# A change to a kernel

A Trainium2 kernel in Tile for eight cores. Each change is traced through the code before it is run; then its result is given, and at the end why.

## The inputs

From the reference program:

~~~python
D_MODEL = 2048
BATCH = 1
SEQ = 512
DEPTH = 1
D_SSD = D_MODEL // 2
D_ATT = D_MODEL // 4
D_SC = D_MODEL // 4
D_MIX = D_SSD + D_ATT + D_SC
SSD_HEAD_DIM = 64
SSD_HEADS = D_SSD // SSD_HEAD_DIM
SSD_GROUPS = 2
SSD_HEADS_PER_GROUP = SSD_HEADS // SSD_GROUPS
SSD_STATE = 128
SSD_CONV = 4
SSD_CHUNK = 128
SSD_CONV_DIM = D_SSD + 2 * SSD_GROUPS * SSD_STATE
ATT_HEAD_DIM = 64
ATT_HEADS = D_ATT // ATT_HEAD_DIM
IDX_HEADS = 8
IDX_DIM = 64
TOPK_MAX = 256
Q_BLOCK = 128
REL_BUCKETS = 32
REL_MAX_DIST = 128
SC_GROUPS = 8
SC_CONV = 3
D_FF = 5632
FFN_CONV = 3
NORM_EPS = 1e-6
IN_SIZES = (D_SSD, SSD_CONV_DIM, SSD_HEADS,
            D_ATT, D_ATT, D_ATT,
            IDX_HEADS * IDX_DIM, IDX_DIM, IDX_HEADS,
            D_SC, D_SC, D_SC)
D_IN_PROJ = (D_SSD + SSD_CONV_DIM + SSD_HEADS + 3 * D_ATT
             + IDX_HEADS * IDX_DIM + IDX_DIM + IDX_HEADS + 3 * D_SC)
kernel_name = "hybrid_ssd_dsa_shortconv_block"
~~~

The reference program's inputs, by name, type and shape, before any split over the cores:

~~~text
x: bfloat16 [1, 512, 2048]
norm_mix: bfloat16 [1, 2048]
w_in: bfloat16 [1, 2048, 6232]
ssd_conv_w: bfloat16 [1, 4, 1536]
ssd_conv_b: bfloat16 [1, 1536]
ssd_dt_bias: bfloat16 [1, 16]
ssd_a_log: bfloat16 [1, 16]
ssd_d: bfloat16 [1, 16]
ssd_norm: bfloat16 [1, 1024]
att_q_norm: bfloat16 [1, 64]
att_k_norm: bfloat16 [1, 64]
rel_bias: bfloat16 [32, 8]
sc_conv_w: bfloat16 [1, 3, 512]
w_out: bfloat16 [1, 2048, 2048]
norm_ffn: bfloat16 [1, 2048]
ffn_w_gate: bfloat16 [1, 2048, 5632]
ffn_w_up: bfloat16 [1, 2048, 5632]
ffn_conv_w: bfloat16 [1, 3, 5632]
ffn_w_down: bfloat16 [1, 5632, 2048]
~~~

## The kernel

This version passes the check below. Parts that the changes do not touch are left out, as marked.

~~~python
import contextlib
import math
import ml_dtypes
import numpy as np
import concourse.bass as bass
import concourse.tile as tile
from concourse import mybir
BF = mybir.dt.bfloat16
F32 = mybir.dt.float32
ACTF = mybir.ActivationFunctionType
ALU = mybir.AluOpType
AX = mybir.AxisListType
# ... lines 13 to 15 left out
NEG = -1e30
O_Z, O_XS, O_B, O_C, O_DT = 0, 1024, 2048, 2304, 2560
O_Q, O_K, O_V, O_QI, O_KI, O_W = 2576, 3088, 3600, 4112, 4624, 4688
O_SB, O_SC, O_SH = 4696, 5208, 5720
def input_shard_spec():
    return {
# ... lines 22 to 26 left out
        "sc_conv_w": (None, None, ALL),
# ... lines 28 to 37 left out
        np.log(np.maximum(n, 16).astype(np.float32) / np.float32(16)) / np.float32(math.log(8.0)) * np.float32(16)
    ).astype(np.int32)
    return np.where(n < 16, n, np.minimum(large, 31))
def _bf(a):
    return np.ascontiguousarray(a, dtype=np.float32).astype(ml_dtypes.bfloat16)
def _constants(nc):
    c = {}
    p = np.arange(128)
    wide = np.zeros((128, 816), np.float32)
    wide[:, 0:128] = np.eye(128)
    wide[:, 128:256] = (p[:, None] <= p[None, :])
    wide[:, 256:384] = (p[:, None] // 64 == p[None, :] // 64) / 64.0
    wide[:, 384:512] = 1.0
    wide[:96, 512:560] = (np.arange(96)[:, None] % 48 == np.arange(48)[None, :])
    wide[:, 560:688] = np.eye(128)[::-1]
    wide[:, 688:816] = np.eye(128) * NEG
    c["bfc"] = nc.inline_tensor(_bf(wide), name="c_bf")
    m2 = np.zeros((128, 129), np.float32)
    m2[:, 0:128] = (p[:, None] % 64 == p[None, :] % 64)
    m2[:, 128] = EPS
    c["m2"] = nc.inline_tensor(m2, name="c_m2")
    f = np.zeros((128, 136), np.float32)
    f[:, 0:128] = (p[:, None] <= p[None, :])
    for r in range(96):
        for h in range(8):
            f[r, 128 + h] = float(h % 2 == r // 48)
    c["f32c"] = nc.inline_tensor(f, name="c_f32")
    f = np.zeros((10, 128 * 3 + 10), np.float32)
    f[0:4, 0:128] = 1.0 / 512
    f[4:8, 128:256] = 1.0 / 512
    f[0:8, 256:384] = 1.0 / 2048
    f[:, 384:394] = np.eye(10)
    c["gm"] = nc.inline_tensor(f, name="c_gm")
    oh = np.zeros((32, 512), np.float32)
    dist = 511 - np.arange(512)
    oh[_bucket(dist), np.arange(512)] = 1.0
    c["onehot"] = nc.inline_tensor(_bf(oh), name="c_onehot")
    m = np.zeros((8, 48, 512), np.float32)
    for core in range(8):
        for b in range(3):
            for i in range(16):
                q = 128 * (b + 1) + 16 * core + i
                m[core, b * 16 + i, q + 1:] = NEG
    c["cmask"] = nc.inline_tensor(_bf(m.reshape(8 * 48, 512)), name="c_cmask")
    return c
def kernel(tc, ins, outs):
    nc = tc.nc
    con = _constants(nc)
    pid = nc.sync.partition_id()
    grp = pid // 4
    grp_pe = nc.tensor.partition_id() // 4
    V, S, G, T = nc.vector, nc.scalar, nc.gpsimd, nc.tensor
    stack = contextlib.ExitStack()
    P = stack.enter_context(tc.sbuf_pool(name="persist", bufs=1))
    psum = stack.enter_context(tc.psum_pool(name="psum", bufs=1))
    x = ins["x"][0]
    win = ins["w_in"][0].rearrange("(k p) c -> p k c", p=128)
    info = {
        False: mybir.DependencyInfo(mybir.DependencyClass.NoSync, mybir.DependencyReason.DATA),
        True: mybir.DependencyInfo(mybir.DependencyClass.Sync, mybir.DependencyReason.DATA),
    }
    def after(later, *earlier, sync=False):
        for e in earlier:
            tc.add_manual_dep(later.ins, e.ins.name, info[sync], reason="order")
        return later
    dma = nc.sync.dma_start
    bulk = []
    def load(out, in_, gate=None):
        d = dma(out=out, in_=in_)
        if len(bulk) >= 3:
            after(d, bulk[-3], sync=True)
        if gate is not None:
            after(d, gate, sync=True)
        bulk.append(d)
        return d
    bfc = P.tile([128, 816], BF, name="bfc")
    m2c = P.tile([128, 129], F32, name="m2c")
    f32c = P.tile([128, 136], F32, name="f32c")
    gmc = P.tile([10, 394], F32, name="gmc")
    sm = P.tile([128, 21], BF, name="sm")
# ... lines 118 to 124 stand in the diff
    w5 = P.tile([128, 16, 128], BF, name="w5")
    wo = P.tile([128, 16, 256], BF, name="wo")
    x1T = P.tile([128, 2, 512], BF, name="x1T")
    ident, trib, blk, ones, dup48, flip, negI = (
        bfc[:, 0:128], bfc[:, 128:256], bfc[:, 256:384], bfc[:, 384:512], bfc[0:96, 512:560],
        bfc[:, 560:688], bfc[:, 688:816])
    epsc = m2c[:, 128:129]
    trif = f32c[:, 0:128]
    stack.enter_context(tc.manual_schedule(engines={mybir.EngineType.PE, mybir.EngineType.SP}))
    phase1 = contextlib.ExitStack()
    A = phase1.enter_context(tc.sbuf_pool(name="phase1", bufs=1))
    scratch = phase1.enter_context(tc.tile_pool(name="dram", bufs=1, space=bass.MemoryType.DRAM))
    NB = {"acc": 4, "s": 2, "t": 2}
    def bank(tag, shape, dt=F32):
        return psum.tile(shape, dt, tag=tag, bufs=NB[tag], name="ps_" + tag)
    def f2k(shape, name):
        return A.tile(shape, F32, name=name, tag="f2k", bufs=5)
    pre0 = S.preload_act_table_set("natural_log_exp_and_others")
    G.memset(sm[:], 0.0)
    G.memset(sm2[:], 0.0)
    hT = A.tile([128, 2, 8, 512], BF, name="hT")
    qir = A.tile([72, 8, 48], BF, name="qir")
    bcr = A.tile([128, 4, 512], BF, name="bcr")
    mkr = A.tile([128, 3, 512], BF, name="mkr")
# ... lines 149 to 166 stand in the diff
    sem = list(cc.sems)
    def send(n, out, in_, wait=True, acquire=None, **kw):
        cc.remote_dma_broadcast_einops(out, in_, remote_sem=sem[n], **kw)
        if wait:
            cc.wait_inc(sem[n], 16, acquire=[acquire if acquire is not None else out])
    def wload(name, cols, gate=None):
        w = A.tile([128, 16, sum(n for _, n in cols)], BF, name=name, tag="w", bufs=3)
        o = 0
        for off, n in cols:
            load(w[:, :, o:o + n], win[:, :, off if isinstance(off, slice) else bass.ds(off, n)], gate=gate)
# ... lines 177 to 191 stand in the diff
        V.scalar_tensor_tensor(hh[:, cs], xo[:, cs], rst[:], gB[:, cs], ALU.mult, ALU.mult)
        tph = bank("t", [128, 4, 128], BF)
        for j in range(4):
            T.transpose(tph[:, j, :], hh[:, 512 * q + 128 * j:512 * q + 128 * j + 128], ident)
        hv = hS[:, q].rearrange("p (h j) t -> p h j t", h=2)
# ... lines 197 to 203 stand in the diff
    dtb = A.tile([128, 2], BF, name="dtb")
    alog = A.tile([128, 2], BF, name="alog")
# ... lines 206 to 232 stand in the diff
    wX = wload("wX", [(O_XS + pid * 128, 128)])
    wZ = wload("wZ", [(O_Z + pid * 128, 128)])
    wS = wload("wS", [(O_SB + pid * 64, 64), (O_SC + pid * 64, 64)])
    xc = A.tile([128, 4, 256], BF, name="xc")
    load(xc[:], x[:, bass.ds(pid * 256, 256)].rearrange("(b p) c -> p b c", p=128))
    dma(out=sm2[:, 0:2], in_=ins["norm_ffn"][0].rearrange("(t p) -> p t", p=128))
    fv = ins["ffn_conv_w"][0].rearrange("t c -> c t")
    for i in range(3):
        dma(out=sm2[:, 2 + i:17 + i:3], in_=fv[0:640, i].rearrange("(j p) -> p j", p=128))
    dma(out=sm2[0:64, 17:20], in_=fv[640:704, :])
    wout = ins["w_out"][0]
    for hf in range(2):
        load(wo[:, 4 * hf:4 * hf + 4, :], wout[512 * hf:512 * hf + 512, :].rearrange("(k p) c -> p k c", p=128))
    load(wo[0:64, 8:16, :], wout[1024:1536, :].rearrange("(k p) c -> p k c", p=64))
    load(wo[64:128, 8:16, :], wout[1536:2048, :].rearrange("(k p) c -> p k c", p=64))
    gw = ins["ffn_w_gate"][0].rearrange("(k p) c -> p k c", p=128)
    uw = ins["ffn_w_up"][0].rearrange("(k p) c -> p k c", p=128)
    for hf in range(8):
        ks = slice(2 * hf, 2 * hf + 2)
        load(wg[:, ks, :], gw[:, ks, 0:640])
        load(wu[:, ks, :], uw[:, ks, 0:640])
    for hf in range(2):
# ... lines 255 to 268 stand in the diff
    accQ = proj(wQ, 74)
# ... lines 270 to 276 stand in the diff
    kix = A.tile([64, 512], BF, name="kix")
    vT = A.tile([128, 512], BF, name="vT")
    S.copy(kix[:], accA[0:64])
    V.tensor_copy(vT[64:128, :], accA[64:128])
    dps = bank("s", [128, 4, 10])
    for b in range(4):
        T.transpose(dps[:, b, :], wdt[:, 128 * b:128 * b + 128], gmc[:, 384:394])
    dt = A.tile([128, 4, 2], F32, name="dt")
    t1 = A.tile([128, 4, 2], F32, name="t1")
    acol = A.tile([128, 2], F32, name="acol")
    V.tensor_tensor(dt[:], dps[:, :, 8:10], dtb[:, None, :].to_broadcast([128, 4, 2]), ALU.add)
    V.scalar_tensor_tensor(t1[:], dt[:], -1.0, dt[:], ALU.mult, ALU.min)
# ... lines 289 to 297 stand in the diff
    T.matmul(wps[:], lhsT=w2[64:72].rearrange("p d t -> p (d t)"), rhs=ident[64:72, 64:72], start=True, stop=True)
    w8 = A.tile([96, 4, 2], F32, name="w8")
    V.tensor_tensor(w8[:].rearrange("p j e -> p (j e)"), wps[:], f32c[0:96, 128:136], ALU.mult)
    wse = A.tile([96, 4], F32, name="wse")
# ... lines 302 to 308 stand in the diff
        if j % 2:
# ... lines 310 to 320 stand in the diff
    V.tensor_copy(sc[0:48, :], scp[:, 0:256])
    S.copy(sc[64:112, :], scp[:, 256:512])
    S.copy(sf[:], scp[:])
    bcs = A.tile([64, 512], BF, name="bcs")
    S.copy(bcs[:], accD[0:64])
    send(3, bcr[:], bcs[:], repeat="R (s i) f -> S (R i) s f", sizes={"s": 4, "i": 16})
    shs = A.tile([128, 512], BF, name="shs")
    S.copy(shs[64:128], accD[64:128])
    G.tensor_copy(smf[:], sm[:])
    G.tensor_copy(smf2[:], sm2[:])
    diag = A.tile([128, 15, 128], BF, name="diag")
    G.tensor_tensor(diag[:, 0:12, :], ident[:, None, :].to_broadcast([128, 12, 128]), sm[:, 0:12, None].to_broadcast([128, 12, 128]), ALU.mult)
    G.tensor_tensor(diag[:, 12:15, :], ident[:, None, :].to_broadcast([128, 3, 128]), sm[:, 18:21, None].to_broadcast([128, 3, 128]), ALU.mult)
    best = A.tile([128, 128], F32, name="best")
    for r in range(16):
        bs = best[0:112, 8 * r:8 * r + 8]
        V.max(bs, sc[0:112, :])
        if r < 15:
            V.match_replace(sc[0:112, :], bs, sc[0:112, :], -3e38)
    bB = A.tile([48, 128], F32, name="bB")
    V.tensor_copy(bB[:], best[64:112, :])
    mm_ = A.tile([48, 128], F32, name="mm_")
    V.tensor_tensor(mm_[:], best[0:48, :], bB[:, ::-1], ALU.max)
    thr = A.tile([48, 1], F32, name="thr")
    V.tensor_reduce(thr[:], mm_[:], AX.X, ALU.min)
    eq = A.tile([48, 512], BF, name="eq")
    cnt = A.tile([48, 1], F32, name="cnt")
    pre = f2k([48, 512], "pre")
    mk = A.tile([48, 512], BF, name="mk")
    V.tensor_scalar(eq[:], sf[:], thr[:], None, ALU.is_equal)
    V.tensor_scalar(mm_[:], mm_[:], thr[:], 0.0, ALU.is_equal, ALU.add, accum_out=cnt[:])
    V.tensor_tensor_scan(pre[:], eq[:], eq[:], 0.0, ALU.add, ALU.max)
    V.scalar_tensor_tensor(eq[:], pre[:], cnt[:], eq[:], ALU.is_le, ALU.mult)
    V.scalar_tensor_tensor(mk[:], sf[:], thr[:], eq[:], ALU.is_le, ALU.subtract)
    send(4, mkr[:], mk[:], repeat="R (b i) f -> S (R i) b f", sizes={"b": 3, "i": 16})
    aps = bank("s", [128, 4, 2])
    T.matmul(aps[:].rearrange("p c h -> p (c h)"), lhsT=trif, rhs=da[:].rearrange("p c h -> p (c h)"), start=True, stop=True)
    acs = A.tile([128, 4, 2], F32, name="acs")
# ... lines 359 to 366 stand in the diff
        for c in range(4):
            T.matmul(ab[:, 128 * c:128 * c + 128], lhsT=dab[:, 2 * c + h, :], rhs=trif, start=True, stop=True)
        exps.append(S.activation(Eh[:, h, :], ab[:], ACTF.Exp))
        sg = f2k([128, 512], "sg")
        for c in range(4):
            S.activation(sg[:, 128 * c:128 * c + 128], ab[:, 128 * c:128 * c + 128], ACTF.Relu, bias=acs[:, c, h:h + 1], scale=-1.0)
        exps.append(S.activation(Lh[:, h, :], sg[:], ACTF.Exp, scale=-1.0))
    ecol = A.tile([128, 2, 4], F32, name="ecol")
    G.tensor_copy(ecol[:], Eh[:].rearrange("p h (c l) -> p h c l", c=4)[:, :, :, 127])
# ... lines 376 to 381 stand in the diff
    S.activation(qr[:], qps[:], ACTF.Ln, bias=epsc)
    exps.append(S.activation(qr[:], qr[:], ACTF.Exp, scale=-0.5))
# ... lines 384 to 390 stand in the diff
    G.tensor_tensor(qn[:], qc[0:64], qr[0:64], ALU.mult)
    G.tensor_tensor(kn[:], qc[64:128], qr[64:128], ALU.mult)
    silus = []
    def conv_silu(j, src, name):
        acc = bank("acc", [128, 512])
        for i, d in enumerate((0, 1, 2, 3)):
            T.matmul(acc[:, d:512], lhsT=diag[:, 4 * j + 3 - d, :], rhs=src(512 - d), start=(i == 0), stop=(i == 3))
        o = A.tile([128, 512], BF, name=name)
# ... lines 399 to 407 stand in the diff
    accZ = proj(wZ, 128)
# ... lines 409 to 435 stand in the diff
    cbm = A.tile([128, 4, 128], BF, name="cbm")
    V.tensor_tensor(cbm[:], cbp[:], trib[:, None, :].to_broadcast([128, 4, 128]), ALU.mult)
    tb = bank("t", [128, 4, 128], BF)
    for c in range(3):
        T.transpose(tb[:, c, :], BT[:, 128 * c:128 * c + 128], ident)
    Bt = A.tile([128, 3, 128], BF, name="Bt")
    S.copy(Bt[:], tb[:, 0:3, :])
    tx = bank("t", [128, 4, 128], BF)
    for c in range(4):
        T.transpose(tx[:, c, :], XT[:, 128 * c:128 * c + 128], ident)
    xdt = A.tile([128, 8, 64], BF, name="xdt")
    V.tensor_tensor(xdt[:], tx[:].rearrange("p c (h d) -> p (c h) d", h=2), dt[:].rearrange("p c h -> p (c h)")[:, :, None].to_broadcast([128, 8, 64]), ALU.mult)
    xdd = A.tile([128, 4, 2, 64], BF, name="xdd")
    Lv = Lh[:].rearrange("p h (c l) -> p h c l", c=4)
    Gh = A.tile([128, 2, 512], BF, name="Gh")
    for h in range(2):
        G.tensor_tensor(Eh[:, h, :], CT[:], Eh[:, h, :], ALU.mult)
# ... lines 453 to 458 stand in the diff
    hst = A.tile([128, 3, 128], F32, name="hst")
    hbf = A.tile([128, 3, 128], BF, name="hbf")
    V.tensor_copy(hst[:, 0, :], stp[:, 0, :])
    for c in (1, 2):
        for h in range(2):
# ... lines 464 to 469 stand in the diff
        for c in range(4):
            ts = slice(128 * c, 128 * c + 128)
            T.matmul(yps[hs, ts], lhsT=xdt[:, 2 * c + h, :], rhs=Gh[:, h, ts], start=True, stop=(c == 0))
            if c:
                T.matmul(yps[hs, ts], lhsT=hbf[:, c - 1, hs], rhs=Ch[:, h, ts], start=False, stop=True)
    yf = f2k([128, 512], "yf")
    V.scalar_tensor_tensor(yf[:], XT[:], smf[:, 15:16], yps[:], ALU.mult, ALU.add)
    V.tensor_tensor(yf[:], yf[:], zs[:], ALU.mult)
    ysq = A.tile([128, 512], BF, name="ysq")
    ysg = A.tile([128, 512], BF, name="ysg")
    V.tensor_scalar(ysg[:], yf[:], smf[:, 16:17], None, ALU.mult)
    S.activation(ysq[:], yf[:], ACTF.Square)
    send(5, ysr[:], ysg[:], repeat="R p f -> S p R f")
    ysp = bank("s", [1, 512])
    T.matmul(ysp[:], lhsT=ones[:, 0:1], rhs=ysq[:], start=True, stop=True)
# ... lines 485 to 510 stand in the diff
        V.tensor_reduce(nm[:], lp[:, :nk], AX.X, ALU.max, negate=True)
        pe = f2k([128, 512], "pe")
        sm_ = A.tile([128, 1], F32, name=f"sm{b}")
        after(S.activation(pe[:, :nk], lp[:, :nk], ACTF.Exp, bias=nm[:], accum_out=sm_[:]), pre1)
        V.reciprocal(sm_[:], sm_[:])
        pb = A.tile([128, 512], BF, name=f"pb{b % 2}")
        V.tensor_scalar(pb[:, :nk], pe[:, :nk], sm_[:], None, ALU.mult)
        tp = bank("t", [128, 4, 128], BF)
        for c in range(b + 1):
            T.transpose(tp[:, c, :], pb[:, 128 * c:128 * c + 128], ident)
# ... lines 521 to 531 stand in the diff
        rl = f2k([128, 512], "rl")
        rg = A.tile([128, 512], BF, name=f"rg{g}")
# ... lines 534 to 565 stand in the diff
    wd = B.tile([128, 44, 256], BF, name="wd")
    wdma = lambda out, in_: after(dma(out=out, in_=in_), s2i, sync=True)
    wdv = ins["ffn_w_down"][0].rearrange("(r c) n -> c r n", r=8)
    for j in range(5):
        wdma(out=wd[:, 8 * j:8 * j + 8, :], in_=wdv[128 * j:128 * j + 128, :, :])
    wd5 = ins["ffn_w_down"][0].rearrange("(r c) n -> r c n", r=8)
    for s_ in range(4):
        wdma(out=wd[:, 40 + s_, :], in_=wd5[:, 640 + 16 * s_:656 + 16 * s_, :])
    actr = [B.tile([128, 8, 512], BF, name=f"actr{j}") for j in range(5)]
    actr.append(B.tile([128, 4, 512], BF, name="actr5"))
    F = [B.tile([128, 8, 256], BF, name=f"F{b}") for b in range(4)]
# ... lines 577 to 585 stand in the diff
    r2 = B.tile([128, 512], F32, name="r2")
    def wsel(w, j):
        return lambda k: w[:, k, 128 * j:128 * j + 128]
    def gate_up(js):
        acc, todo = {}, []
        for j in js:
            if j < 5:
                acc[j] = (bank("acc", [128, 512]), bank("acc", [128, 512]))
                todo += [(acc[j][0], wsel(wg, j)), (acc[j][1], wsel(wu, j))]
            else:
# ... lines 596 to 613 stand in the diff
            ups = acc[j][1][0:n] if j < 5 else acc[j][0][64:128]
            gpad = gpads[j % 2]
            V.tensor_tensor(gpad[0:n, 2:514], gps, r2[0:n], ALU.mult)
            ga = B.tile([128, 512], F32, name=f"ga{j % 2}")
            fc = smf2[:, 2 + 3 * j:5 + 3 * j]
            V.tensor_scalar(ga[0:n], gpad[0:n, 0:512], fc[0:n, 0:1], None, ALU.mult)
            for i in (1, 2):
                V.scalar_tensor_tensor(ga[0:n], gpad[0:n, i:i + 512], fc[0:n, i:i + 1], ga[0:n], ALU.mult, ALU.add)
            gs = B.tile([128, 512], BF, name=f"gs{j % 2}")
            after(S.activation(gs[0:n], ga[0:n], ACTF.Silu), gate_up.r2exp)
            us = B.tile([128, 512], BF, name=f"us{j % 2}")
            V.tensor_tensor(us[0:n], ups, r2[128 - n:128], ALU.mult)
            ac = B.tile([128, 512], BF, name=f"ac{j % 3}")
            V.tensor_tensor(ac[0:n], us[0:n], gs[0:n], ALU.mult)
            if j < 5:
                cc.remote_dma_broadcast_einops(actr[j][:], ac[:], remote_sem=sem[j], repeat="R p f -> S p R f")
            else:
                cc.remote_dma_broadcast_einops(actr[j][:], ac[0:64], remote_sem=sem[j], repeat="R (s i) f -> S (R i) s f", sizes={"s": 4, "i": 16})
    gate_up((0, 1))
    for j in range(2, 6):
        gate_up((j,))
    for j in range(6):
        cc.wait_inc(sem[j], 16, acquire=[actr[j][:]])
    op = [bank("s" if b < 2 else "t", [128, 256]) for b in range(4)]
    out = outs[0][0]
    def down(b, js):
        bs = slice(128 * b, 128 * b + 128)
        for j in js:
            for r in range(8 if j < 5 else 4):
                T.matmul(op[b][:], lhsT=actr[j][:, r, bs], rhs=wd[:, 8 * j + r, :], start=(j == 0 and r == 0), stop=(j == 5 and r == 3))
                if j == 0 and r == 0:
                    for ct in range(2):
                        T.matmul(op[b][:, 128 * ct:128 * ct + 128], lhsT=x1T[:, ct, bs], rhs=ident, start=False, stop=False)
        if js[-1] == 5:
            fb = B.tile([128, 256], BF, name=f"fb{b}")
            (V.tensor_copy if b % 2 else S.copy)(fb[:], op[b][:])
            cc.remote_dma_broadcast_einops(F[b][:], fb[:], remote_sem=sem[6 + b], repeat="R p f -> S p R f")
    down(0, range(5))
    down(1, range(5))
    down(0, (5,))
    down(1, (5,))
    down(2, range(6))
    down(3, range(6))
    for b in range(4):
        cc.wait_inc(sem[6 + b], 16, acquire=[F[b][:]])
        dma(out=out[128 * b:128 * b + 128, :].rearrange("p (r c) -> p r c", r=8), in_=F[b][:])
    stack.close()
~~~

## The check

Each version is built for the chip and then run in the instruction-level simulator with its race detector on. The run must end, and the outputs must be finite and agree with the reference within bounds. A version can fail by a data race, a semaphore race, a deadlock, NaN or inf, wrong values, a read of memory that it has not written, or a refusal by the build. The simulator fills memory that was never written with NaN and refuses most reads of bytes that still belong to an earlier tile. Tile gives a tile its slot at its first write; tiles of one tag take their slots in the order in which the code first writes them, while other ready work may be reordered; a deadlock over slots is found when the kernel is built.

## Change 1, to the kernel above

~~~diff
--- before.py
+++ after.py
@@ -118,7 +118,7 @@
     smf = P.tile([128, 21], F32, name="smf")
     sm2 = P.tile([128, 20], BF, name="sm2")
     smf2 = P.tile([128, 20], F32, name="smf2")
-    x1g = P.tile([128, 8, 2, 512], BF, name="x1g")
+    x1g = P.tile([128, 2, 8, 512], BF, name="x1g")
     ss2r = P.tile([8, 512], F32, name="ss2r")
     wg = P.tile([128, 16, 640], BF, name="wg")
     wu = P.tile([128, 16, 640], BF, name="wu")
@@ -149,18 +149,24 @@
     ysr = A.tile([128, 8, 512], BF, name="ysr")
     ssr = A.tile([8, 512], F32, name="ssr")
     m2r = A.tile([128, 8, 512], BF, name="m2r")
-    xo = A.tile([128, 1024], BF, name="xo", tag="e2k", bufs=4)
-    gB = A.tile([128, 1024], BF, name="gB", tag="e2k", bufs=4)
+    def e4k(shape, dt, name):
+        return A.tile(shape, dt, name=name, tag="e4k", bufs=3)
+    xg = e4k([128, 2, 1024], BF, "xg")
+    xo, gB = xg[:, 0], xg[:, 1]
+    sh = e4k([128, 2, 1024], BF, "sh")
+    sq, hh = sh[:, 0], sh[:, 1]
     for h in range(2):
-        dma(out=xo[64 * h:64 * h + 64, :], in_=x[bass.ds(pid * 64, 64), 1024 * h:1024 * h + 1024])
+        dma(out=xo[64 * h:64 * h + 64].rearrange("t (q c) -> t q c", q=2),
+            in_=x[bass.ds(pid * 64, 64), :].rearrange("t (q h c) -> t h q c", q=2, h=2)[:, h])
     dma(out=m2c[:], in_=con["m2"][:, :])
     for h in range(2):
-        dma(out=gB[64 * h:64 * h + 64, :], in_=ins["norm_mix"][0:1, 1024 * h:1024 * h + 1024].to_broadcast([64, 1024]))
+        dma(out=gB[64 * h:64 * h + 64].rearrange("t (q c) -> t q c", q=2),
+            in_=ins["norm_mix"][0:1, :].rearrange("o (q h c) -> o h q c", q=2, h=2)[:, h].to_broadcast([64, 2, 512]))
     dma(out=bfc[:, 0:128], in_=con["bfc"][:, 0:128])
     cc = tc.collective(
         replica_groups=GROUPS,
         shared_outs=[hT[:], qir[:], bcr[:], mkr[:], ysr[:], ssr[:], m2r[:], x1g[:], ss2r[:]],
-        sems=11,
+        sems=14,
     )
     cstack = contextlib.ExitStack()
     cc = cstack.enter_context(cc)
@@ -177,15 +183,13 @@
             o += n
         return w
     wQ = wload("wQ", [(O_QI + pid * 64, 64), (slice(O_W, O_W + 8), 8), (O_DT + pid * 2, 2)])
-    sq = A.tile([128, 1024], BF, name="sq", tag="e2k", bufs=4)
     sx = A.tile([128, 1], F32, name="sx")
-    S.activation(sq[:], xo[:], ACTF.Square, accum_out=sx[:])
+    S.activation(sq, xo, ACTF.Square, accum_out=sx[:])
     pss = bank("s", [128, 1])
     T.matmul(pss[:], lhsT=m2c[:, 0:128], rhs=sx[:], start=True, stop=True)
     rst = A.tile([128, 1], F32, name="rst")
     S.activation(rst[:], pss[:], ACTF.Ln, bias=epsc, scale=1.0 / 2048)
     S.activation(rst[:], rst[:], ACTF.Exp, scale=-0.5)
-    hh = A.tile([128, 1024], BF, name="hh", tag="e2k", bufs=4)
     hS = A.tile([128, 2, 8, 64], BF, name="hS")
     for q in range(2):
         cs = slice(512 * q, 512 * q + 512)
@@ -197,7 +201,10 @@
         cp = [(V.tensor_copy if h else S.copy)(hv[:, h], tph[:, :, 64 * h:64 * h + 64]) for h in range(2)]
         send(q, hT[:, q], hS[:, q].rearrange("p k t -> p (k t)"), repeat="R p f -> S p R f")
     gate = cp[1]
-    wA = wload("wA", [(slice(O_KI, O_KI + 64), 64), (O_V + pid * 64, 64)], gate=gate)
+    wA = A.tile([128, 16, 128], BF, name="wA", tag="w", bufs=3)
+    for q in range(2):
+        for o, c in ((0, O_KI), (64, O_V + pid * 64)):
+            load(wA[:, 8 * q:8 * q + 8, o:o + 64], win[:, 8 * q:8 * q + 8, bass.ds(c, 64)], gate=gate)
     relb = A.tile([32, 1], BF, name="relb")
     onehot = A.tile([32, 512], BF, name="onehot")
     cmask = A.tile([48, 512], BF, name="cmask")
@@ -206,27 +213,26 @@
     sdma = nc.scalar.dma_start
     dma(out=f32c[:], in_=con["f32c"][:, :])
     dma(out=gmc[:], in_=con["gm"][:, :])
-    dma(out=bfc[:, 128:816], in_=con["bfc"][:, 128:816])
     dma(out=dtb[:], in_=ins["ssd_dt_bias"][0:1, :].to_broadcast([128, 2]))
     dma(out=alog[:], in_=ins["ssd_a_log"][0:1, :].to_broadcast([128, 2]))
+    dma(out=bfc[:, 128:816], in_=con["bfc"][:, 128:816])
+    scv = ins["ssd_conv_w"][0].rearrange("t c -> c t")
+    sbv = ins["ssd_conv_b"].rearrange("o c -> c o")
+    for j, off in ((1, 1024 + grp * 128), (2, 1280 + grp * 128), (0, pid * 128)):
+        dma(out=sm[:, 4 * j:4 * j + 4], in_=scv[bass.ds(off, 128), :])
+    dma(out=sm[64:128, 18:21], in_=ins["sc_conv_w"][0].rearrange("t c -> c t"))
     wD = A.tile([128, 16, 128], BF, name="wD", tag="w", bufs=3)
     load(wD[:, :, 64:128], win[:, :, bass.ds(O_SH + pid * 64, 64)])
     dma(out=cmask[:], in_=con["cmask"][bass.ds(pid * 48, 48), :])
     for s_ in range(4):
         load(wD[:, :, 16 * s_:16 * s_ + 16], win[:, :, bass.ds(O_B + 128 * s_ + pid * 16, 16)])
-    scv = ins["ssd_conv_w"][0].rearrange("t c -> c t")
-    sbv = ins["ssd_conv_b"].rearrange("o c -> c o")
     dma(out=relb[:], in_=ins["rel_bias"][:, :])
     dma(out=onehot[:], in_=con["onehot"][:, :])
-    for j, off in ((1, 1024 + grp * 128), (2, 1280 + grp * 128)):
-        dma(out=sm[:, 4 * j:4 * j + 4], in_=scv[bass.ds(off, 128), :])
+    for j, off in ((1, 1024 + grp * 128), (2, 1280 + grp * 128), (0, pid * 128)):
         dma(out=sm[:, 12 + j:13 + j], in_=sbv[bass.ds(off, 128), :])
     wC = wload("wC", [(O_Q + pid * 64, 64), (O_K + pid * 64, 64)])
     dma(out=sm[0:64, 17:18], in_=ins["att_q_norm"].rearrange("o d -> d o"))
     dma(out=sm[64:128, 17:18], in_=ins["att_k_norm"].rearrange("o d -> d o"))
-    dma(out=sm[:, 0:4], in_=scv[bass.ds(pid * 128, 128), :])
-    dma(out=sm[:, 12:13], in_=sbv[bass.ds(pid * 128, 128), :])
-    dma(out=sm[64:128, 18:21], in_=ins["sc_conv_w"][0].rearrange("t c -> c t"))
     for h in range(2):
         dma(out=sm[64 * h:64 * h + 64, 15:16], in_=ins["ssd_d"][0:1, h:h + 1].to_broadcast([64, 1]))
     dma(out=sm[:, 16:17], in_=ins["ssd_norm"].rearrange("o c -> c o"))
@@ -255,14 +261,11 @@
         ks = slice(8 * hf, 8 * hf + 8)
         load(w5[:, ks, 0:64], gw[:, ks, 640:704])
         load(w5[:, ks, 64:128], uw[:, ks, 640:704])
-    def proj(w, m):
-        acc = bank("acc", [128, 512])
-        n = 0
-        for q in range(2):
-            for kk in range(8):
-                k = (kk // 4) * 8 + 4 * q + kk % 4
-                T.matmul(acc[:m], lhsT=w[:, k, :], rhs=hT[:, q, :, 64 * kk:64 * kk + 64], start=(n == 0), stop=(n == 15))
-                n += 1
+    def proj(w, m, acc=None, ks=(0, 16)):
+        if acc is None:
+            acc = bank("acc", [128, 512])
+        for k in range(*ks):
+            T.matmul(acc[:m], lhsT=w[:, k, :], rhs=hT[:, k // 8, :, 64 * (k % 8):64 * (k % 8) + 64], start=(k == 0), stop=(k == 15))
         return acc
     own = lambda a: a.rearrange("p (b s i) -> p b s i", b=4, s=8)[:, 1:4]
     ownd = lambda a: a.rearrange("p s (b i) -> p b s i", b=3)
@@ -270,7 +273,7 @@
     aS = A.tile([72, 8, 48], BF, name="aS")
     wdt = f2k([10, 512], "wdt")
     V.tensor_copy(ownd(aS[64:72]), own(accQ[64:72]))
-    S.copy(ownd(aS[0:64]), own(accQ[0:64]))
+    aSq = S.copy(ownd(aS[0:64]), own(accQ[0:64]))
     send(2, qir[:], aS[:], rearrange="R p S f -> S p R f")
     V.tensor_copy(wdt[:], accQ[64:74])
     accA = proj(wA, 128)
@@ -289,9 +292,11 @@
     S.activation(t1[:], t1[:], ACTF.Exp)
     S.activation(t1[:], t1[:], ACTF.Ln, bias=1.0)
     V.scalar_tensor_tensor(dt[:], dt[:], 0.0, t1[:], ALU.max, ALU.add)
-    S.activation(acol[:], alog[:], ACTF.Exp)
+    after(S.activation(acol[:], alog[:], ACTF.Exp), aSq)
     da = A.tile([128, 4, 2], F32, name="da")
     V.scalar_tensor_tensor(da[:], dt[:], -1.0, acol[:, None, :].to_broadcast([128, 4, 2]), ALU.mult, ALU.mult)
+    dab = e4k([128, 8, 128], F32, "dab")
+    G.tensor_copy(dab[:], da[:].rearrange("p c h -> p (c h)")[:, :, None].to_broadcast([128, 8, 128]))
     w2 = A.tile([72, 2, 48], BF, name="w2")
     V.tensor_copy(w2[64:72], qir[64:72, 0:1, :].to_broadcast([8, 2, 48]))
     wps = bank("s", [96, 8])
@@ -302,7 +307,7 @@
     V.tensor_reduce(wse[:], w8[:], AX.X, ALU.add)
     lw = A.tile([96, 4, 48], BF, name="lw")
     V.tensor_tensor(lw[:], dup48[:, None, :].to_broadcast([96, 4, 48]), wse[:, :, None].to_broadcast([96, 4, 48]), ALU.mult)
-    rel = A.tile([96, 4, 512], BF, name="rel", tag="e4k")
+    rel = e4k([96, 4, 512], BF, "rel")
     for j in range(4):
         rp = bank("s" if j % 2 else "t", [96, 512])
         T.matmul(rp[:], lhsT=qir[0:64, 2 * j:2 * j + 2, :].rearrange("p a t -> p (a t)"), rhs=kix[:], start=True, stop=True)
@@ -310,11 +315,12 @@
             V.tensor_scalar(rel[:, j, :], rp[:], 0.0, None, ALU.max)
         else:
             S.activation(rel[:, j, :], rp[:], ACTF.Relu)
-    accD = proj(wD, 128)
+    accD = proj(wD, 128, ks=(0, 4))
     scp = bank("acc", [48, 512])
     T.matmul(scp[:], lhsT=ident[0:48, 0:48], rhs=cmask[:], start=True, stop=False)
     for j in range(4):
         T.matmul(scp[:], lhsT=lw[:, j, :], rhs=rel[:, j, :], start=False, stop=(j == 3))
+    proj(wD, 128, accD, (4, 16))
     sc = A.tile([128, 256], F32, name="sc")
     sf = f2k([48, 512], "sf")
     G.memset(sc[:], NEG)
@@ -359,8 +365,6 @@
     V.tensor_copy(acs[:], aps[:])
     Eh = A.tile([128, 2, 512], BF, name="Eh")
     Lh = A.tile([128, 2, 512], BF, name="Lh")
-    dab = A.tile([128, 8, 128], F32, name="dab", tag="e4k")
-    G.tensor_copy(dab[:], da[:].rearrange("p c h -> p (c h)")[:, :, None].to_broadcast([128, 8, 128]))
     exps = []
     for h in range(2):
         ab = bank("s", [128, 512])
@@ -376,6 +380,19 @@
     accC = proj(wC, 128)
     qsq = A.tile([128, 512], BF, name="qsq")
     S.activation(qsq[:], accC[:], ACTF.Square)
+    accX = proj(wX, 128)
+    xpre = A.tile([128, 512], BF, name="xpre")
+    S.copy(xpre[:], accX[:])
+    rps = bank("s", [1, 512])
+    T.matmul(rps[:], lhsT=relb[:], rhs=onehot[:], start=True, stop=True)
+    grow = A.tile([1, 640], BF, name="grow")
+    G.memset(grow[:], NEG)
+    S.copy(grow[:, 0:512], rps[:])
+    gd = scratch.tile([1, 640], BF, name="gd")
+    sdma(out=gd[:], in_=grow[:])
+    Tz = A.tile([128, 512], BF, name="Tz")
+    gda = gd[:]
+    sdma(out=Tz[:], in_=bass.AP(gda.tensor, gda.offset, [[1, 128], [1, 512]]))
     qps = bank("s", [128, 512])
     T.matmul(qps[:], lhsT=blk, rhs=qsq[:], start=True, stop=True)
     qr = f2k([128, 512], "qr")
@@ -384,7 +401,7 @@
     qkf = A.tile([128, 1], F32, name="qkf")
     G.tensor_scalar(qkf[0:64], smf[0:64, 17:18], 0.125, None, ALU.mult)
     G.tensor_copy(qkf[64:128], smf[64:128, 17:18])
-    qc = A.tile([128, 512], F32, name="qc", tag="e2k", bufs=4)
+    qc = e4k([128, 512], F32, "qc")
     S.activation(qc[:], accC[:], ACTF.Copy, scale=qkf[:])
     qn = A.tile([64, 512], BF, name="qn")
     kn = A.tile([64, 512], BF, name="kn")
@@ -399,9 +416,6 @@
         silus.append(after(S.activation(o[:], acc[:], ACTF.Silu, bias=smf[:, 12 + j:13 + j]), *exps))
         return o
     bsrc = lambda s0: (lambda n: bcr[:, bass.ds(grp_pe + s0, 1), 0:n].rearrange("p s t -> p (s t)"))
-    accX = proj(wX, 128)
-    xpre = A.tile([128, 512], BF, name="xpre")
-    S.copy(xpre[:], accX[:])
     BT = conv_silu(1, bsrc(0), "BT")
     CT = conv_silu(2, bsrc(2), "CT")
     XT = conv_silu(0, lambda n: xpre[:, 0:n], "XT")
@@ -409,27 +423,7 @@
     zs = A.tile([128, 512], BF, name="zs")
     silus.append(after(S.activation(zs[:], accZ[:], ACTF.Silu), *exps))
     pre1 = after(S.preload_act_table_set("natural_log_exp_and_others"), *silus)
-    rps = bank("s", [1, 512])
-    T.matmul(rps[:], lhsT=relb[:], rhs=onehot[:], start=True, stop=True)
-    grow = A.tile([1, 640], BF, name="grow")
-    G.memset(grow[:], NEG)
-    S.copy(grow[:, 0:512], rps[:])
-    gd = scratch.tile([1, 640], BF, name="gd")
-    sdma(out=gd[:], in_=grow[:])
-    Tz = A.tile([128, 512], BF, name="Tz")
-    gda = gd[:]
-    sdma(out=Tz[:], in_=bass.AP(gda.tensor, gda.offset, [[1, 128], [1, 512]]))
-    m2 = A.tile([128, 512], BF, name="m2")
-    accS = proj(wS, 128)
-    sbs = A.tile([128, 512], BF, name="sbs")
-    scm = A.tile([128, 512], BF, name="scm")
-    S.copy(sbs[64:128], accS[0:64])
-    V.tensor_tensor(scm[64:128], accS[64:128], shs[64:128], ALU.mult)
-    scc = bank("s", [128, 512])
-    for i, d in enumerate((0, 1, 2)):
-        T.matmul(scc[64:128, d:512], lhsT=diag[64:128, 14 - d, 64:128], rhs=scm[64:128, 0:512 - d], start=(i == 0), stop=(i == 2))
-    V.tensor_tensor(m2[64:128, :], scc[64:128], sbs[64:128], ALU.mult)
-    cbp = bank("s", [128, 4, 128])
+    cbp = bank("acc", [128, 4, 128])
     for c in range(4):
         ts = slice(128 * c, 128 * c + 128)
         T.matmul(cbp[:, c, :], lhsT=BT[:, ts], rhs=CT[:, ts], start=True, stop=True)
@@ -453,6 +447,8 @@
         V.tensor_tensor(xdd[:, :, h, :], xdt[:].rearrange("p (c h) d -> p c h d", h=2)[:, :, h, :], Lv[:, h, :, 127:128].to_broadcast([128, 4, 64]), ALU.mult)
         V.tensor_tensor(Gh[:, h, :], cbm[:].rearrange("p c l -> p (c l)"), Lh[:, h, :], ALU.mult)
     Ch = Eh
+    m2 = A.tile([128, 512], BF, name="m2")
+    accS = proj(wS, 128, ks=(0, 8))
     stp = bank("s", [128, 3, 128])
     for c in range(3):
         T.matmul(stp[:, c, :], lhsT=Bt[:, c, :], rhs=xdd[:, c].rearrange("p h d -> p (h d)"), start=True, stop=True)
@@ -464,6 +460,11 @@
             hs = slice(64 * h, 64 * h + 64)
             V.scalar_tensor_tensor(hst[:, c, hs], hst[:, c - 1, hs], ecol[:, h, c:c + 1], stp[:, c, hs], ALU.mult, ALU.add)
     S.copy(hbf[:], hst[:])
+    proj(wS, 128, accS, (8, 16))
+    sbs = A.tile([128, 512], BF, name="sbs")
+    scm = A.tile([128, 512], BF, name="scm")
+    S.copy(sbs[64:128], accS[0:64])
+    V.tensor_tensor(scm[64:128], accS[64:128], shs[64:128], ALU.mult)
     yps = bank("s", [128, 512])
     for h in range(2):
         hs = slice(64 * h, 64 * h + 64)
@@ -485,26 +486,36 @@
     yss = f2k([1, 512], "yss")
     S.copy(yss[:], ysp[:])
     send(6, ssr[:], yss[:], repeat="R p f -> S (R p) f")
+    scc = bank("s", [128, 512])
+    for i, d in enumerate((0, 1, 2)):
+        T.matmul(scc[64:128, d:512], lhsT=diag[64:128, 14 - d, 64:128], rhs=scm[64:128, 0:512 - d], start=(i == 0), stop=(i == 2))
+    V.tensor_tensor(m2[64:128, :], scc[64:128], sbs[64:128], ALU.mult)
     tv = bank("t", [128, 4, 64], BF)
     for c in range(4):
         T.transpose(tv[:, c, :], vT[64:128, 128 * c:128 * c + 128], ident[64:128, 64:128])
     vt = A.tile([128, 4, 64], BF, name="vt")
     S.copy(vt[:], tv[:])
     lps = {}
-    for b in (0, 3, 2, 1):
+    for b in range(4):
         nk = 128 * (b + 1)
         lps[b] = bank("acc", [128, 512])
         T.matmul(lps[b][:, :nk], lhsT=qn[:, 128 * b:128 * b + 128], rhs=kn[:, :nk], start=True, stop=False)
         T.matmul(lps[b][:, :nk], lhsT=flip, rhs=Tz[:, 384 - 128 * b:512], start=False, stop=(b == 0))
     ops_ = bank("s", [64, 512])
-    for b in (3, 2, 1):
+    for b in (1, 2, 3):
         nk = 128 * (b + 1)
         T.matmul(lps[b][:, :nk], lhsT=negI, rhs=mkr[:, b - 1, :nk], start=False, stop=True)
     def pv(b, pt):
         for c in range(b + 1):
             T.matmul(ops_[:, 128 * b:128 * b + 128], lhsT=vt[:, c, :], rhs=pt[:, c, :], start=(c == 0), stop=(c == b))
+    def put(b, pt):
+        pv(b, pt)
+        if b % 2:
+            th = slice(256 * (b // 2), 256 * (b // 2) + 256)
+            V.tensor_copy(m2[0:64, th], ops_[:, th])
+            send(7 + b // 2, m2r[:, :, th], m2[:, th], repeat="R p f -> S p R f")
     late = None
-    for b in (0, 3, 2, 1):
+    for b in range(4):
         nk = 128 * (b + 1)
         lp = lps[b]
         nm = A.tile([128, 1], F32, name=f"nm{b}")
@@ -521,11 +532,9 @@
         pt = A.tile([128, 4, 128], BF, name=f"pt{b % 2}")
         (V.tensor_copy if b in (0, 2) else S.copy)(pt[:, 0:b + 1, :], tp[:, 0:b + 1, :])
         if late:
-            pv(*late)
+            put(*late)
         late = (b, pt)
-    pv(*late)
-    V.tensor_copy(m2[0:64, :], ops_[:])
-    send(7, m2r[:], m2[:], repeat="R p f -> S p R f")
+    put(*late)
     for g in range(2):
         rp = bank("t", [128, 512])
         T.matmul(rp[:], lhsT=gmc[0:8, 128 * g:128 * g + 128], rhs=ssr[:], start=True, stop=True)
@@ -534,32 +543,38 @@
         after(S.activation(rl[:], rp[:], ACTF.Ln, bias=epsc), pre1)
         S.activation(rg[:], rl[:], ACTF.Exp, scale=-0.5)
         V.tensor_tensor(ysr[:, 4 * g:4 * g + 4, :], ysr[:, 4 * g:4 * g + 4, :], rg[:, None, :].to_broadcast([128, 4, 512]), ALU.mult)
-    x1o = A.tile([128, 2, 512], BF, name="x1o", tag="e2k", bufs=4)
-    x1q = A.tile([128, 2, 512], BF, name="x1q", tag="e2k", bufs=4)
+    x1oq = e4k([128, 2, 2, 512], BF, "x1oq")
+    x1o, x1q = x1oq[:, 0], x1oq[:, 1]
     s2p = bank("s", [1, 512])
-    accs = [bank("acc", [128, 512]) for _ in range(2)]
+    accs = {}
+    for th in range(2):
+        for ct in range(2):
+            cs = slice(128 * ct, 128 * ct + 128)
+            acc = accs[th, ct] = bank("acc", [128, 256])
+            for k in range(8):
+                T.matmul(acc[:], lhsT=wo[:, k, cs], rhs=ysr[:, k, 256 * th:256 * th + 256], start=(k == 0), stop=False)
+            for b in range(2):
+                T.matmul(acc[:, 128 * b:128 * b + 128], lhsT=xc[:, 2 * th + b, cs], rhs=ident, start=False, stop=False)
+    for th in range(2):
+        ts = slice(256 * th, 256 * th + 256)
+        for ct in range(2):
+            cs = slice(128 * ct, 128 * ct + 128)
+            acc = accs[th, ct][:]
+            for k in range(8, 16):
+                T.matmul(acc, lhsT=wo[:, k, cs], rhs=m2r[:, k - 8, ts], start=False, stop=(k == 15))
+            V.tensor_scalar(x1o[:, ct, ts], acc, smf2[:, ct:ct + 1], None, ALU.mult)
+            send(9 + 2 * th + ct, x1g[:, ct, :, ts], x1o[:, ct, ts], wait=False, repeat="R p f -> S p R f")
+            S.activation(x1q[:, ct, ts], acc, ACTF.Square)
+            S.copy(x1T[:, ct, ts], acc)
     for ct in range(2):
-        cs = slice(128 * ct, 128 * ct + 128)
-        for k in range(8):
-            T.matmul(accs[ct][:], lhsT=wo[:, k, cs], rhs=ysr[:, k, :], start=(k == 0), stop=False)
-        for b in range(4):
-            T.matmul(accs[ct][:, 128 * b:128 * b + 128], lhsT=xc[:, b, cs], rhs=ident, start=False, stop=False)
-    for ct in range(2):
-        cs = slice(128 * ct, 128 * ct + 128)
-        acc = accs[ct]
-        for k in range(8, 16):
-            T.matmul(acc[:], lhsT=wo[:, k, cs], rhs=m2r[:, k - 8, :], start=False, stop=(k == 15))
-        V.tensor_scalar(x1o[:, ct, :], acc[:], smf2[:, ct:ct + 1], None, ALU.mult)
-        send(8 + ct, x1g[:, :, ct, :], x1o[:, ct, :], wait=False, repeat="R p f -> S p R f")
-        S.activation(x1q[:, ct, :], acc[:], ACTF.Square)
-        S.copy(x1T[:, ct, :], acc[:])
         T.matmul(s2p[:], lhsT=ones[:, 0:1], rhs=x1q[:, ct, :], start=(ct == 0), stop=(ct == 1))
     s2 = f2k([1, 512], "s2")
     s2i = V.tensor_copy(s2[:], s2p[:])
-    send(10, ss2r[:], s2[:], wait=False, repeat="R p f -> S (R p) f")
-    for ct in range(2):
-        cc.wait_inc(sem[8 + ct], 16, acquire=[x1g[:, :, ct, :]])
-    cc.wait_inc(sem[10], 16, acquire=[ss2r[:]])
+    send(13, ss2r[:], s2[:], wait=False, repeat="R p f -> S (R p) f")
+    for th in range(2):
+        for ct in range(2):
+            cc.wait_inc(sem[9 + 2 * th + ct], 16, acquire=[x1g[:, ct, :, 256 * th:256 * th + 256]])
+    cc.wait_inc(sem[13], 16, acquire=[ss2r[:]])
     cstack.close()
     phase1.close()
     B = stack.enter_context(tc.sbuf_pool(name="phase2", bufs=1, reuse_waits="tile"))
@@ -577,9 +592,10 @@
     cc = stack.enter_context(tc.collective(
         replica_groups=GROUPS, shared_outs=[a[:] for a in actr] + [f[:] for f in F], sems=10))
     sem = list(cc.sems)
-    def mm(acc, w, ct):
+    def mm(acc, w, ct, th=None):
+        ts = slice(0, 512) if th is None else slice(256 * th, 256 * th + 256)
         for r in range(8):
-            T.matmul(acc, lhsT=w(2 * r + ct), rhs=x1g[:, r, ct, :], start=(ct == 0 and r == 0), stop=(ct == 1 and r == 7))
+            T.matmul(acc[:, ts], lhsT=w(2 * r + ct), rhs=x1g[:, ct, r, ts], start=(ct == 0 and r == 0), stop=(ct == 1 and r == 7))
     gpads = [B.tile([128, 514], BF, name=f"gpad{i}") for i in range(2)]
     for gpad in gpads:
         G.memset(gpad[:, 0:2], 0.0)
@@ -596,18 +612,19 @@
                 acc[j] = (bank("acc", [128, 512]),)
                 todo += [(acc[j][0], wsel(w5, 0))]
         if js[0] == 0:
-            for a, w in todo:
-                mm(a[:], w, 0)
-            r2p = bank("s", [128, 512])
-            T.matmul(r2p[:], lhsT=gmc[0:8, 256:384], rhs=ss2r[:], start=True, stop=True)
-            after(S.activation(r2[:], r2p[:], ACTF.Ln, bias=epsc), pre1)
-            gate_up.r2exp = S.activation(r2[:], r2[:], ACTF.Exp, scale=-0.5)
-            for a, w in todo:
-                mm(a[:], w, 1)
+            for th in range(2):
+                for ct in range(2):
+                    if th and ct:
+                        r2p = bank("s", [128, 512])
+                        T.matmul(r2p[:], lhsT=gmc[0:8, 256:384], rhs=ss2r[:], start=True, stop=True)
+                        after(S.activation(r2[:], r2p[:], ACTF.Ln, bias=epsc), pre1)
+                        gate_up.r2exp = S.activation(r2[:], r2[:], ACTF.Exp, scale=-0.5)
+                    for a, w in todo:
+                        mm(a, w, ct, th)
         else:
             for a, w in todo:
                 for ct in range(2):
-                    mm(a[:], w, ct)
+                    mm(a, w, ct)
         for j in js:
             n = 128 if j < 5 else 64
             gps = acc[j][0][0:n]
~~~

### Trace

1. The hunks in order.
 - x1g goes from [128,8,2,512] to [128,2,8,512], same bytes.
 - xo, gB, sq, hh leave tag e2k for two 4 KiB e4k tiles (bufs=3); x and norm_mix columns are permuted; sems 11 to 14.
 - The wA load becomes four DMAs. The sm loads and bfc[:,128:816] move.
 - proj takes k in order, with optional acc and ks. aSq orders acol.
 - dab moves ahead of rel, both e4k. accD is split around scp.
 - accX, rps, grow, gd, Tz move up; qc becomes e4k; cbp goes from bank s to acc.
 - accS is split around stp; scc moves after send 6.
 - Attention runs b=0..3; m2 is sent in halves on sems 7 and 8.
 - The output projection uses four [128,256] banks, sems 9 to 12; ss2r uses 13.
 - mm gains th; the first gate_up loops over th and ct.

2. Does the permutation agree with proj? xo[64h+t, 512q+c] now holds x column 1024q+512h+c. The transpose of block (q,j) lands in hS[:, q] at index 4h+j, which is chunk 8q+4h+j. proj reads `hT[:, k // 8, :, 64 * (k % 8):...]` with weight chunk k. For k=0: q=0, h=0, j=0. For k=6: q=0, h=1, j=2, column 512+256=768=128·6. For k=15: q=1, h=1, j=3, column 1024+512+384=1920=128·15. gB has the same view, and m2c sums partitions equal modulo 64, so the norm still covers all 2048 columns. The weights and activations pair up.

3. Tag e4k, in order of first write: xg, sh, dab, rel, qc, x1oq. The sizes are 4, 4, 4 (8·128·4), 4, 2 and 4 KiB. Three slots make 12 KiB, against 4·2 KiB of e2k plus one 4 KiB slot before, so space is level. Can a slot wait be circular? rel needs a slot from xg, whose last readers are the two scalar_tensor_tensor calls making hh. qc needs one from sh, last read by the hh transposes. x1oq needs dab or rel, last read by the ab and scp matmuls. dab itself needs da only, through dps, which PE issues before wps. Every release stands earlier in the chain, so no cycle arises here.

4. sq and hh share tile sh but sit in different halves, and sq is never read. Nothing reads unwritten bytes: xo and gB each get both 64-partition halves, each with two 512 runs.

5. sm columns: 0:4, 4:8, 8:12 from the first j loop; 12, 13, 14 from the second; 15, 16, 17, and 18:21 by their own DMAs. `G.memset(sm[:], 0.0)` covers the rest. scv and sbv are defined before their first use. bfc[:,128:816] still precedes wD, and its first user (dup48) comes later. wA columns 0:64 are KI and 64:128 are V, in two k halves of 8: all 16 chunks are filled. `bass.ds(c, 64)` gets a plain integer for O_KI; no printed line does that elsewhere, so a small doubt stays with the builder.

6. Tag w with three slots: wQ, wA, wD, then wC after accQ, wX after accA, wZ after all of accD, wS after accC. SP is in program order. accD now ends after scp, which needs cmask, lw, rel and ident. cmask is loaded inside the wD sequence, before wZ; dup48 and f32c are earlier. relb and onehot also precede wC, so rps does not depend on a load behind wS. Is there a loop through wS? It waits for accC, whose inputs (wC, hT) and PE predecessors (ab, from dab and trif) need no later SP load.

7. Banks, tag acc, up to the output projection: accQ, accA, accD, scp, accC, accX, BT, CT, XT, accZ, cbp, accS, lps0..3, four accs. In turn accC takes accQ's bank, accX accA's, BT and CT those of accD and scp, XT and accZ those of accC and accX, cbp and accS those of BT and CT. Each is released by ScalarE or VectorE reads needing only earlier PE work: accC by qsq and qc, accD by bcs and shs. lps0..3 take the banks of XT, accZ, cbp, accS, all read before.

8. Tag s, from aps to s2p: aps, ab0, ab1, rps, qps, stp, yps, ysp, scc, ops_, s2p over two banks. stp waits for rps (read by grow). yps needs hbf, from stp. scc takes yps's bank after yf. ops_ takes ysp's after yss. s2p takes scc's after m2[64:128]. PE never stands before its own releaser.

9. Do the split groups lose partial sums? accD's second part has start=(k==0), false for 4..15, and scp has its own bank; accS with stp likewise. The Trainium skill's PSUM page says a first_mm clears bits in the whole bank for the written quadrants; in mm, th=1 issues start=True at columns 256:512 of a bank holding columns 0:256. On one bank the order is (0,0),(0,1),(1,0),(1,1), so the first half's sum is finished at ct=1, r=7. Only bits are cleared, and the data stays. This closes.

10. Attention. At b=1, put(0) issues pv(0). At b=2, pv(1), then a copy of ops_[:, 0:256] and send 7. At b=3, pv(2). At the end, pv(3), a copy of 256:512 and send 8. The copy and pv(2) share a bank on different engines; they touch one Tile tensor, whose same-bank accesses are serialized. pt0 is rewritten at b=2 after pv(0), which PE issued at b=1. m2[64:128] comes from scc, earlier. The diff leaves out lines between the softmax parts; their indices were already keyed on b.

11. Semaphores: 0..6 unchanged, m2r 7 and 8, x1g 9+2·th+ct = 9, 10, 11, 12, ss2r 13. That is 14, each used for one send and one `wait_inc(…, 16)`. Every core issues send 7 before its wait 7, so the new early wait is symmetric.

12. accs: each bank gets start at k=0 over all 256 columns, then xc adds at 128·b with chunk 2·th+b, then m2r[..., ts]. m2r's second half is read only for th=1, acquired by sem 8. x1q is whole for s2p after both th. x1g[:, ct, :, ts] is [128,8,256], matching "p R f"; mm reads x1g[:, ct, r, ts] with weight 2r+ct, the old pairing. r2p waits on ss2r, acquired before phase 2; its s bank follows s2p.

13. grow, gd and Tz move as a block: memset, copy, DMA out, DMA in, all by tracked tiles as written. The largest Tz index is 127+511=638, below 640. The aSq edge is NoSync with both ends on ScalarE, aSq first.

14. No step ended in a failure. The riskiest new access is the per-half m2r/x1g exchange, closed by `acquire=[x1g[:, ct, :, 256 * th:256 * th + 256]]` and one semaphore per piece. Leftover doubt lies in builder handling of the integer ds. The forecast is that this version passes.

Verdict before the run: it passes the check (chance of passing: 84 in 100).

### Result

The version passed the check.

## Why change 1 passed

A near version deadlocked:

~~~text
concourse.bass_interp.DeadlockException: Deadlock detected!
Tile wZ_222 (needed by I-223, InstDMACopy from kernel.py::106) is waiting for a slot of tag 'w' of pool 'phase1' (bufs=3); all of that tag's slots are held by wC_212, wD_200, wX_220.
Tile rel_331 (needed by I-334, InstActivation from kernel.py::315) is waiting for a slot of tag 'e4k' of pool 'phase1' (bufs=1); all of that tag's slots are held by dab_319.
If the tiles on a line above must be live at the same time, raise bufs= for their tag or give some of them another tag.
Core 0, ins I-225, InstDMACopy from kernel.py::106 deadlocked waiting for instruction I-223, InstDMACopy from kernel.py::106 to start in instruction I-225
[cut]
~~~

From that version to this one (the hunks that bear on the fault; 4 others are left out):

~~~diff
--- before.py
+++ after.py
@@ -150,12 +150,16 @@
     ssr = A.tile([8, 512], F32, name="ssr")
     m2r = A.tile([128, 8, 512], BF, name="m2r")
-    xo = A.tile([128, 1024], BF, name="xo", tag="e2k", bufs=4)
-    gB = A.tile([128, 1024], BF, name="gB", tag="e2k", bufs=4)
+    def e4k(shape, dt, name):
+        return A.tile(shape, dt, name=name, tag="e4k", bufs=3)
+    xg = e4k([128, 2, 1024], BF, "xg")
+    xo, gB = xg[:, 0], xg[:, 1]
+    sh = e4k([128, 2, 1024], BF, "sh")
+    sq, hh = sh[:, 0], sh[:, 1]
     for h in range(2):
-        dma(out=xo[64 * h:64 * h + 64, :].rearrange("t (q c) -> t q c", q=2),
+        dma(out=xo[64 * h:64 * h + 64].rearrange("t (q c) -> t q c", q=2),
             in_=x[bass.ds(pid * 64, 64), :].rearrange("t (q h c) -> t h q c", q=2, h=2)[:, h])
     dma(out=m2c[:], in_=con["m2"][:, :])
     for h in range(2):
-        dma(out=gB[64 * h:64 * h + 64, :].rearrange("t (q c) -> t q c", q=2),
+        dma(out=gB[64 * h:64 * h + 64].rearrange("t (q c) -> t q c", q=2),
             in_=ins["norm_mix"][0:1, :].rearrange("o (q h c) -> o h q c", q=2, h=2)[:, h].to_broadcast([64, 2, 512]))
     dma(out=bfc[:, 0:128], in_=con["bfc"][:, 0:128])
@@ -294,5 +296,5 @@
     da = A.tile([128, 4, 2], F32, name="da")
     V.scalar_tensor_tensor(da[:], dt[:], -1.0, acol[:, None, :].to_broadcast([128, 4, 2]), ALU.mult, ALU.mult)
-    dab = A.tile([128, 8, 128], F32, name="dab", tag="e4k")
+    dab = e4k([128, 8, 128], F32, "dab")
     G.tensor_copy(dab[:], da[:].rearrange("p c h -> p (c h)")[:, :, None].to_broadcast([128, 8, 128]))
     w2 = A.tile([72, 2, 48], BF, name="w2")
@@ -306,5 +308,5 @@
     lw = A.tile([96, 4, 48], BF, name="lw")
     V.tensor_tensor(lw[:], dup48[:, None, :].to_broadcast([96, 4, 48]), wse[:, :, None].to_broadcast([96, 4, 48]), ALU.mult)
-    rel = A.tile([96, 4, 512], BF, name="rel", tag="e4k")
+    rel = e4k([96, 4, 512], BF, "rel")
     for j in range(4):
         rp = bank("s" if j % 2 else "t", [96, 512])
~~~

The riskiest place is tag `e4k`, because `dab` is now first written before `rel`. Both are 4 KiB tiles, and `dab` is read by the `ab` matmuls, `lhsT=dab[:, 2 * c + h, :]`. Those stand on PE after the `scp` matmuls that read `rel[:, j, :]`.

In the near version the tag had one slot. The message says `rel` is "waiting for a slot of tag 'e4k' of pool 'phase1' (bufs=1)", held by `dab`. PE is under the manual schedule, so `rel` waited for `dab` to be released by matmuls that stand behind matmuls that need `rel`. The `wZ` line is likely a consequence: its `w` slot is freed by `wD`, whose last matmuls, `proj(wD, 128, accD, (4, 16))`, also stand behind `scp` on PE.

`tag="e4k", bufs=3` removes the cycle. The first-write order is `xg`, `sh`, `dab`, `rel`, `qc`, `x1oq`. `rel` finds a slot beside `dab`'s, since `xg` and `sh` are both last read while `hh` and `hS` are made. In the kernel before the change `rel` came first and `dab` after it, so one slot sufficed. The rule, from the message: a tile waits while all slots of its tag are held.

On a chip. No chip run of this version is shown, and a pass in the simulator leaves that open.

The trace in hindsight. Right, and step 3 decided it: it found that no slot wait is circular, which is what the near run's message turns on.

Step 9 holds: with the order (0,0),(0,1),(1,0),(1,1) on one bank, the first half ends before `start=True` at th=1. Step 11 is false in treating `wait_inc` on semaphore 7 as an "early wait" at its place in the code: the call only declares the coming count and itself holds no engine, and this core's later accesses of that half of `m2r` wait for it. Its conclusion that the exchange is safe still stands.

Step 3's "4·2 KiB of e2k plus one 4 KiB slot" recounts to 12 KiB, equal to three 4 KiB slots. Step 13's 127+511=638 holds.

The pass settles the doubt on `bass.ds(c, 64)` with a plain integer.

To carry over. When a tile's first write moves ahead of another of the same tag, check on the in-order engine whether the first tile's last reader stands behind the second tile's reader, and whether the tag has a slot for both.
